# A change to a kernel

A Trainium2 kernel in raw Bass. Each change is traced through the code before it is run; then its result is given, and at the end why.

## The inputs

From the reference program:

~~~python
D_MODEL = 1024
BATCH = 1
SEQ = 512
DEPTH = 2
N_A_LAYERS = DEPTH // 2
N_B_LAYERS = DEPTH - N_A_LAYERS
EPS = 1e-6
A_HEADS = 8
A_DK = 128
A_DV = 256
A_QK_W = A_HEADS * A_DK
A_V_W = A_HEADS * A_DV
A_CONV_CH = 2 * A_QK_W + A_V_W
A_IN_W = A_CONV_CH + A_V_W + 2 * A_HEADS
CONV_W = 4
CHUNK = 64
B_Q_HEADS = 32
B_KV_HEADS = 4
B_GROUP = B_Q_HEADS // B_KV_HEADS
B_HD = 64
B_W = B_Q_HEADS * B_HD
B_KV_W = B_KV_HEADS * B_HD
WINDOW = 128
BLOCK = 128
N_BUCKETS = 32
MAX_DIST = 128
N_MIXERS = 2
POOL_WINDOWS = (2, 4, 8, 16)
N_POOL_GROUPS = len(POOL_WINDOWS)
POOL_GROUP_DIM = D_MODEL // N_POOL_GROUPS
CONV_KERNEL = 31
D_FF = ((8 * D_MODEL // 3 + 255) // 256) * 256
RMS_EPS = 1e-6
LN_EPS = 1e-5
FFN_RESIDUAL_WEIGHT = 0.5
N_POOL_LAYERS = len(range(0, DEPTH, N_MIXERS))
N_CONV_LAYERS = len(range(1, DEPTH, N_MIXERS))
_drawn_inputs = setup_inputs
def setup_inputs(seed=0):
    out = dict(first_inputs(seed))
    for name, value in second_inputs(seed + 1).items():
        if name != "x":
            out[name + "_2"] = value
    return out
def setup_inputs(seed=0):
    import zlib
    import numpy as np
    out = dict(_drawn_inputs(seed))
    spreads = {}
    factors = {'a_norm': 2.756,
     'a_o_gain': 4.891,
     'kv_norm': 8.0,
     'k_gain': 8.0,
     'b_norm': 8.0,
     'b_q_gain': 8.0,
     'b_sinks': 64.0,
     'pool_b_2': 200.0,
     'conv_b_pw1_2': 200.0,
     'conv_b_dw_2': 200.0,
     'conv_ln_b_2': 200.0,
     'conv_b_pw2_2': 200.0,
     'norm_g_2': 8.0,
     'ffn_w_in_2': 4.272,
     'ffn_w_out_2': 4.262,
     'pool_w_2': 2.956,
     'pool_scale_2': 32.184,
     'conv_w_pw1_2': 35.339,
     'conv_w_dw_2': 35.662,
     'conv_ln_g_2': 64.0,
     'conv_w_pw2_2': 26.998}
    for name, (base, spread) in spreads.items():
        noise = np.random.default_rng([zlib.crc32(name.encode()), seed]).standard_normal(out[name].shape)
        drawn = base * np.exp(spread * noise) if base else spread * noise
        out[name] = __import__('jax').numpy.asarray(drawn.astype(out[name].dtype))
    for name, factor in factors.items():
        out[name] = (out[name] * factor).astype(out[name].dtype)
    return out
~~~

## The kernel

This version passes the check below. Parts that the changes do not touch are left out, as marked.

~~~python
import math
from contextlib import ExitStack
import numpy as np
import concourse.bass as bass
from concourse import mybir
F32 = mybir.dt.float32
F32R = mybir.dt.float32r
ACT = mybir.ActivationFunctionType
ALU = mybir.AluOpType
P = 128
D = 1024
T = 512
KC = D // P
TC = T // P
A_HEADS, A_DK, A_DV, TAPS = 8, 128, 256, 4
# ... lines 16 to 19 left out
B_HEADS, B_KV, B_HD = 32, 4, 64
# ... lines 21 to 23 left out
FF = 2816
FF_STEPS = FF // 256
# ... lines 26 to 28 left out
POOL_PAD = 8
# ... lines 30 to 34 left out
A_TILES = "IIII" + A_BODY * (A_PAIRS - 1) + "IIOO"
# ... lines 36 to 38 left out
TILES = A_TILES + "II" + B_TILES
T_KV = len(A_TILES)
T_B = T_KV + 2
T_FF = [len(TILES)]
TILES += FF_TILES
T_POOL = len(TILES)
# ... lines 45 to 49 left out
T_PW1 = len(TILES)
TILES += "I" * 8
T_PW2 = len(TILES)
# ... lines 53 to 56 left out
CHUNK_CREDIT, SPLIT_CREDIT, IN_CREDIT, OUT_CREDIT = 1, 2, 4, 8
def chunks_before(t):
    return sum(CHUNKS[k] for k in TILES[:t])
def in_before(t):
# ... lines 61 to 65 left out
def at(f, t, i, period):
    return f(t) if i is None else i * (f(t + period) - f(t)) + f(t)
class Marks:
    def __init__(self, sem, names):
        self.sem, self.names = sem, names
# ... lines 71 to 82 left out
    def before(self, eng, name, i=0):
        eng.wait_ge(self.sem, i * self.n + (self.pos[name] + 1))
# ... lines 85 to 92 left out
PARAMS = {}
# ... lines 94 to 99 left out
        PARAMS[name] = row
# ... lines 101 to 104 left out
        PARAMS[name] = row
        row += n
_place()
def build(nc, x, a_norm, a_w_in, a_conv, a_A_log, a_dt_bias, a_o_gain, a_w_out, kv_norm, w_kv,
# ... lines 109 to 112 left out
    with ctx:
        def sb(name, shape, dt=F32, into=ctx):
            return into.enter_context(nc.sbuf_tensor(name, shape, dt))
        def sem(name):
            return ctx.enter_context(nc.semaphore(name))
        xT = sb("xT", [P, KC, T])
        h_hi = sb("h_hi", [P, KC, T], F32R)
        h_lo = sb("h_lo", [P, KC, T], F32R)
# ... lines 121 to 125 left out
        cols = sb("cols", [P, 5 * P])
        ident = sb("ident", [P, P])
        ones = sb("ones", [P, P])
# ... lines 129 to 133 left out
        eps = sb("eps", [P, 4])
        tok = sb("tok", [P, 16])
# ... lines 136 to 139 left out
        a_dt = sb("a_dt", [P, A_HEADS])
        wab_raw = sb("wab_raw", [P, KC, 16])
# ... lines 142 to 147 stand in the diff
            n_rb = sb("n_rb", [P, T], into=s)
            n_rstd = sb("n_rstd", [P, T], into=s)
            n_h = sb("n_h", [P, 2, T], into=s)
# ... lines 151 to 177 left out
        with ExitStack() as s:
# ... lines 179 to 183 left out
            bias_cur = sb("bias_cur", [P, 2, 4, 2 * P], into=s)
# ... lines 185 to 187 left out
            with ExitStack() as s2:
                kvf = sb("kvf", [P, 4, T], into=s2)
                kv_sq = sb("kv_sq", [P, 2, T], into=s2)
                k_tok = sb("k_tok", [P, TC, B_KV, 2, B_HD], into=s2)
# ... lines 192 to 194 left out
            probs_T = sb("probs_T", [P, 2, 2, 4, P], into=s)
        with ExitStack() as s:
# ... lines 197 to 206 stand in the diff
            glu_s = sb("glu_s", [P, 2, T], into=s)
            dw_y = sb("dw_y", [P, KC, T], into=s)
# ... lines 209 to 217 left out
        rel_scratch = nc.dram_tensor("rel_scratch", [B_HEADS, 3 * P], F32, kind="Internal").ap()
        rel_band = bass.AP(tensor=rel_scratch.tensor, offset=0, ap=[[3 * P, B_HEADS], [1, P], [1, 2 * P]])
        ps = ctx.enter_context(nc.psum_tensor("ps", [P, 8, T], F32))
# ... lines 221 to 224 left out
        in_free = sem("in_free")
        out_free = sem("out_free")
# ... lines 227 to 229 left out
        sq_ready, sum_ready, stat_ready = sem("sq_ready"), sem("sum_ready"), sem("stat_ready")
        root_ready, inv_ready, wide_ready, bcast_ready, rstd_ready = (
            sem("root_ready"), sem("inv_ready"), sem("wide_ready"), sem("bcast_ready"), sem("rstd_ready"))
        hf_ready, h_hi_ready, h_ready = sem("hf_ready"), sem("h_hi_ready"), sem("h_ready")
        x_loaded, rows_clear, rows_loaded, small_loaded = (
            sem("x_loaded"), sem("rows_clear"), sem("rows_loaded"), sem("small_loaded"))
        cols_ready, x_ready = sem("cols_ready"), sem("x_ready")
# ... lines 237 to 245 stand in the diff
        out_stored, y_ready, y_pe = sem("out_stored"), sem("y_ready"), sem("y_pe")
        def col(name, k):
            c = PARAMS[name] + k
            return cols[:, c:c + 1]
# ... lines 250 to 253 left out
        def load(sp, t, src, i=None, period=0):
            sp.wait_ge(lo_done, at(lambda u: u - 2 + SPLIT_CREDIT + 1, t, i, period))
# ... lines 256 to 258 left out
        def round_tile(act, t, i=None, period=0):
            act.wait_ge(raw_loaded[t % 2], at(lambda u: 16 * (u // 2 + 1), t, i, period))
            if t >= 2 or i is not None:
                act.wait_ge(chunk_done, at(lambda u: chunks_before(u - 1) + CHUNK_CREDIT, t, i, period))
            nc.scalar.activation(w_hi[:, t % 2], w_raw[:, t % 2], ACT.Copy).then_inc(hi_done, 1)
        def split_tile(dve, t, i=None, period=0):
            dve.wait_ge(hi_done, at(lambda u: u + 1, t, i, period))
            nc.vector.tensor_tensor(w_lo[:, t % 2], w_raw[:, t % 2], w_hi[:, t % 2].bitcast(F32),
                                    ALU.subtract).then_inc(lo_done, 1)
        def arriving(pe, h_from, wh, wl, banks):
            for k in range(KC):
                pe.wait_ge(h_ready, h_from + k + 1)
# ... lines 271 to 277 left out
        def products(dst, terms):
            for k, (wh, wl, xh, xl) in enumerate(terms):
                last = k == len(terms) - 1
                nc.tensor.matmul(dst, wh, xh, start=(k == 0), stop=False)
# ... lines 282 to 288 stand in the diff
            if kind == "I":
                bank = 2 * ((in_before(t) // 2) % 2)
                pe.wait_ge(in_free, at(in_before, t, i, period) + (IN_CREDIT if all_free else IN_CREDIT - 2))
                if h_from is not None:
                    arriving(pe, h_from, wh, wl, (bank, bank + 1))
                    return
                for c in range(2):
                    terms = []
                    for k in range(KC):
# ... lines 298 to 303 stand in the diff
                for n in range(8):
                    pe.wait_ge(out_free, at(out_before, t, i, period) + (n - 4 + OUT_CREDIT + 1))
                    terms = []
                    for k in range(2):
                        w = slice(k * D + n * P, k * D + n * P + P)
                        terms.append((wh[:, w], wl[:, w], a_hi[:, buf, k], a_lo[:, buf, k]))
                    products(ps[:, 4 + n % 4], terms).then_inc(chunk_done, 1)
        def add_chunks(dve, t, ns, i=None, period=0, scale=1.0, bias=None, stat=None):
            for n in ns:
                dve.wait_ge(chunk_done, at(chunks_before, t, i, period) + (n + 1 + CHUNK_CREDIT))
                src = ps[:, 4 + n % 4]
                if bias is not None:
                    ins = nc.vector.scalar_tensor_tensor(xT[:, n], src, col(bias, n), xT[:, n], ALU.add, ALU.add)
                else:
                    ins = nc.vector.scalar_tensor_tensor(xT[:, n], src, scale, xT[:, n], ALU.mult, ALU.add)
                ins.then_inc(out_free, 1)
                if stat is not None and n >= 2:
                    dve_sum(dve, stat, n - 1)
        def wait_chunk(eng, t, c, i=None, period=0):
            eng.wait_ge(chunk_done, at(chunks_before, t, i, period) + (c + 1 + CHUNK_CREDIT))
        def out_added(eng, t, n):
            eng.wait_ge(out_free, out_before(t) + n + 1 + OUT_CREDIT)
        def in_all_free(eng, t, i=None, period=0):
            eng.wait_ge(in_free, at(in_before, t, i, period) + IN_CREDIT)
        def out_all_free(eng, t, i=None, period=0):
            eng.wait_ge(out_free, at(out_before, t, i, period) + OUT_CREDIT)
        def act_squares(act, m, ready, src=None):
            for n in range(KC):
                ready(act, n)
                if n >= 2:
                    act.wait_ge(sum_ready, 7 * m + n - 1)
                elif m and n == 1:
                    act.wait_ge(stat_ready, m)
# ... lines 337 to 361 stand in the diff
            if n > 1:
# ... lines 363 to 368 stand in the diff
                dve.wait_ge(sum_ready, 7 * m + 7)
# ... lines 370 to 389 stand in the diff
                wait_chunk(dve, prev_tile, 1)
            for n in range(KC + 1):
                if n < KC:
                    if n >= 2:
                        dve.wait_ge(h_ready, 8 * q + n - 1)
                    nc.vector.scalar_tensor_tensor(n_h[:, n % 2], xT[:, n], col(*gain(n)), rstd,
                                                   ALU.mult, ALU.mult).then_inc(hf_ready, 1)
                if n >= 1:
                    dve.wait_ge(h_hi_ready, 8 * q + n)
                    nc.vector.tensor_tensor(h_lo[:, n - 1], n_h[:, (n - 1) % 2],
                                            h_hi[:, n - 1].bitcast(F32), ALU.subtract).then_inc(h_ready, 1)
        def act_h(act, q, after={}):
            for n in range(KC):
                act.wait_ge(hf_ready, 8 * q + n + 1)
# ... lines 404 to 409 stand in the diff
        gates_dve = Marks(sem("gates_dve"), ["z", "pos", "u", "um1", "lost", "rinv", "corr", "l2",
                                             "sp", "g", "ncum", "neg", "be"])
        gates_act = Marks(sem("gates_act"), ["abc", "beta", "abs", "exp", "ln", "alog", "cum", "kdec", "last"])
# ... lines 413 to 740 left out
        def act_a(act, i):
            fn = nc.scalar.activation
            last = last_pair(i)
# ... lines 744 to 1000 left out
        NB = 2 * len("IIO")
# ... lines 1002 to 1010 left out
        b_dve = Marks(sem("b_dve"), [f"{x}{pp}" for pp in range(2) for x in
# ... lines 1012 to 1147 left out
        def pe_b(pe, j, pp):
            mm, tr = nc.tensor.matmul, nc.tensor.transpose
            m = lambda name, ins: b_pe.done(f"{name}{pp}", ins)
            last = last_step(j, pp)
# ... lines 1152 to 1232 left out
        def act_b(act, j, pp):
            fn = nc.scalar.activation
            t = T_B + 2 + 3 * pp
            last = last_step(j, pp)
# ... lines 1237 to 1290 left out
        def dve_b(dve, j, pp):
            v = nc.vector
            t = T_B + 2 + 3 * pp
            last = last_step(j, pp)
# ... lines 1295 to 1344 left out
            if not last:
                split_tile(dve, t + 2, j, NB)
            b_pe.wait(dve, f"pv3{pp}", j)
            for c in range(2):
                o = ps[:, 6:8].rearrange("p k (b c q) -> p c k b q", b=2, c=2)[:, c]
                z = zb_gate[:, pp, c].rearrange("p (k b q) -> p k b q", k=2, b=2)
# ... lines 1351 to 1378 stand in the diff
            s = (t - T_FF[f] + 1) // 3
# ... lines 1380 to 1410 stand in the diff
            for d in range(2):
                n = 2 * base + d + 1
# ... lines 1413 to 1428 stand in the diff
                    split_tile(dve, u + 3, i, 6)
# ... lines 1430 to 1463 stand in the diff
                step(pool.affine_select(out=band[:, g], in_=band[:, g], compare_op=ALU.is_ge, fill=0.0,
                                        base=half - POOL_PAD - 1, pattern=[[0, TC], [1, width_]],
                                        channel_multiplier=-1))
                pool.wait_ge(pool_consts, n)
                own = band[:, g, :, POOL_PAD:POOL_PAD + P]
                step(nc.gpsimd.tensor_tensor(own, own, ident[:].rearrange("p (o q) -> p o q", o=1)
                                             .to_broadcast([P, TC, P]), ALU.subtract))
            return n
        POOL_CONSTS = 4 + sum((2 << g) - 1 for g in range(4)) + 4 * (TC + 2)
        def pe_pool(pe, q):
            mm = nc.tensor.matmul
# ... lines 1475 to 1492 stand in the diff
                    src = lambda c: pool_g[:, g, c, (n % 2) * P:(n % 2) * P + P]
                    for c in range(TC):
                        mm(dst[:, c * P:c * P + P], src(c), band[:, g, c, POOL_PAD:POOL_PAD + P],
                           start=c == 0, stop=False)
                    for c in range(TC):
# ... lines 1498 to 1500 left out
                        if c < TC - 1:
                            mm(dst[:, c * P + P:c * P + P + POOL_PAD], src(c), band[:, g, c, POOL_PAD + P:],
                               start=False, stop=False)
                    ins.then_inc(chunk_done, 1)
            pe.wait_ge(lo_done, T_POOL + 1 + SPLIT_CREDIT)
# ... lines 1506 to 1537 stand in the diff
        dw_step = sem("dw_step")
# ... lines 1539 to 1546 left out
        def pe_taps(pe, i=None):
            pe.wait_ge(glu_lo_done, KC // 2 if i is None else i + 1)
            pe.wait_ge(taps_added, KC if i is None else i * 2 + 2)
            for c in range(2):
                pe.wait_ge(diag_ready, 4 * (KC // 2) - 2 + 2 * c if i is None else i * 4 + (2 + 2 * c))
                products(ps[:, 4 + c], [(diag_hi[:, c, j], diag_lo[:, c, j], glu_hi[:, c, j:j + T],
                                         glu_lo[:, c, j:j + T]) for j in range(PE_TAPS)]).then_inc(taps_done, 1)
        def pe_conv(pe, m, q):
# ... lines 1555 to 1567 left out
            for n in range(KC):
                pe.wait_ge(sq_ready, 8 * m + n + 1)
# ... lines 1570 to 1572 left out
                ins.then_inc(sum_ready if n < KC - 1 else stat_ready, 1)
# ... lines 1574 to 1585 left out
        def act_glu(act, base, i=None):
# ... lines 1587 to 1589 left out
            for c in range(2):
                wait_chunk(act, t + 1, c, i, NC)
                act.wait_ge(in_free, at(in_before, t, i, NC) + (2 * c - 2 + IN_CREDIT))
                bias = (col("pw1_b", KC + base + c) if i is None
# ... lines 1594 to 1601 left out
        def act_conv(act, m):
# ... lines 1603 to 1610 left out
            def silu(n):
                ln_dve.wait(act, f"n{n}")
                ln_act.done(f"s{n}", nc.scalar.activation(dw_y[:, n], dw_y[:, n], ACT.Silu, bias=col("ln_b", n),
                                                          scale=col("ln_g", n)))
# ... lines 1615 to 1633 left out
        def dve_glu(dve, base, i=None):
            v, t = nc.vector, T_PW1 + base
            for c in range(2):
# ... lines 1637 to 1640 left out
                bias = col("pw1_b", n) if i is None else cols[:, bass.ds(i * 2 + (PARAMS["pw1_b"] + n), 1)]
# ... lines 1642 to 1644 left out
        def dve_taps(dve, i=None, t=None):
# ... lines 1646 to 1653 left out
            before = KC // 2 - 1
# ... lines 1655 to 1669 left out
        def dve_taps_add(dve, i=None):
            for c in range(2):
                y = dw_y[:, KC - 2 + c:KC - 1 + c] if i is None else dw_y[:, bass.ds(i * 2 + c, 1)]
                done = DW_STEPS - 1 + c
                before = KC // 2 - 1
                dve.wait_ge(dw_step, before * DW_STEPS + done if i is None else i * DW_STEPS + done)
                dve.wait_ge(taps_done, KC + c + 1 if i is None else i * 2 + (c + 3))
                nc.vector.tensor_tensor(y, y, ps[:, 4 + c:5 + c, :], ALU.add).then_inc(taps_added, 1)
        def dve_conv(dve, m):
            v = nc.vector
            dve.wait_ge(glu_hi_done, 1)
            v.tensor_tensor(taps_lo[:].rearrange("p j n -> p (j n)"), tap_rows, taps_hi[:].rearrange("p j n -> p (j n)").bitcast(F32),
                            ALU.subtract).then_inc(taps_split, 2)
# ... lines 1683 to 1702 left out
            dve_pair(dve, T_PW2, dw_y[:, 0:2])
            split_tile(dve, T_PW2 + 1)
            scaled(4)
            scaled(5)
# ... lines 1707 to 1721 stand in the diff
            sp.wait_ge(rows_clear, 1)
            load_rows(sp, 1)
        def over_partitions(v, n):
            return bass.AP(tensor=v.tensor, offset=v.offset, ap=[[0, P], [1, n]])
# ... lines 1726 to 1767 left out
        def gp_setup(pool):
            n = 0
            def step(ins):
                nonlocal n
                n += 1
                ins.then_inc(setup_const, 1)
                pool.wait_ge(setup_const, n)
# ... lines 1775 to 1884 left out
        T_A_END, T_B_END = T_KV, T_FF[0]
        def added(t):
            return lambda e, n: out_added(e, t, n)
        def end_of(f):
            return T_FF[f] + 2 + 3 * (FF_STEPS - 1)
        def gain_of(name, first=0):
            return lambda n: (name, first + n)
        block = ctx.enter_context(nc.Block())
        @block.sync
        def _(sp):
# ... lines 1895 to 1947 left out
            for s in range(4):
                load(sp, T_PW2 + s, rows256(pw2_w[0], slice(256 * s, 256 * s + 256)))
            ff(3)
            sp_output(sp)
        @block.gpsimd
# ... lines 1953 to 1965 stand in the diff
            act_setup(act)
            act_squares(act, 0, lambda e, n: e.wait_ge(x_ready, n + 1))
            act.wait_ge(small_loaded, SMALL)
            nc.scalar.activation(wab_hi[:], wab_raw[:], ACT.Copy).then_inc(wab_round, 1)
            round_tile(act, 0)
# ... lines 1971 to 1981 left out
            act_h(act, 1)
            kv_act.begin(act)
            act_kv(act)
            with act.Fori(0, B_KV - 1) as j:
                for pp in range(2):
# ... lines 1987 to 2012 stand in the diff
            dve_setup(dve)
            dve_rstd(dve, 0, meanwhile=dve_first_tile)
            dve.wait_ge(cols_ready, 1)
            dve_h(dve, 0, 0, gain_of("a_norm"))
# ... lines 2017 to 2019 left out
            dve.wait_ge(h_ready, KC)
# ... lines 2021 to 2023 left out
            gates_act.wait(dve, "last")
# ... lines 2025 to 2028 left out
            dve_h(dve, 1, 1, gain_of("kv_norm"))
            kv_dve.begin(dve)
            dve_kv(dve)
            with dve.Fori(0, B_KV - 1) as j:
                for pp in range(2):
# ... lines 2034 to 2059 stand in the diff
        def _(pe):
            pe_setup(pe)
            pe.wait_ge(cols_ready, 1)
            pe_stat(pe, 0, 0)
# ... lines 2064 to 2071 left out
            pe_stat(pe, 1, T_KV)
            kv_pe.begin(pe)
            pe_kv(pe)
            with pe.Fori(0, B_KV - 1) as j:
                for pp in range(2):
# ... lines 2077 to 2096 stand in the diff
        "k_gain", "rel_bias", "b_norm", "b_w_in", "b_q_gain", "b_sinks", "b_w_out", "norm_g_2", "ffn_w_in_2",
        "ffn_w_out_2", "pool_w_2", "pool_b_2", "pool_scale_2", "conv_w_pw1_2", "conv_b_pw1_2", "conv_w_dw_2",
# ... lines 2099 to 2114 left out
~~~

## The check

Each version is built for the chip and then run in the instruction-level simulator with its race detector on. The run must end, and the outputs must be finite and agree with the reference within bounds. A version can fail by a data race, a semaphore race, a deadlock, NaN or inf, wrong values, a read of memory that it has not written, or a refusal by the build. The simulator fills memory that was never written with NaN and refuses most reads of bytes that still belong to an earlier tile.

## Change 1, to the kernel above

~~~diff
--- before.py
+++ after.py
@@ -142,6 +142,7 @@
         wab_hi = sb("wab_hi", [P, KC, 16], F32R)
         wab_lo = sb("wab_lo", [P, KC, 16], F32R)
         NORM_COLS = 7 * T
+        B_COLS = 15688
         with ExitStack() as s:
             n_sq = sb("n_sq", [P, 2, T], into=s)
             n_sum = sb("n_sum", [P, T], into=s)
@@ -197,10 +198,10 @@
             sb("below_c", [P, NORM_COLS], into=s)
             f_gate = sb("f_gate", [P, 2, T], into=s)
             f_hid = sb("f_hid", [P, 2, T], into=s)
-            inv_cnt = sb("inv_cnt", [P, 4, T + 2 * POOL_PAD], into=s)
+            pool_g = sb("pool_g", [P, 4, TC, 256], into=s)
+            pool_bs = sb("pool_bs", [P, KC], into=s)
+            sb("above_b", [P, B_COLS - 4 * T - 4 * TC * 256 - KC], into=s)
             band = sb("band", [P, 4, TC, P + 2 * POOL_PAD], into=s)
-            pool_g = sb("pool_g", [P, 4, TC, 256], into=s)
-            pool_y = sb("pool_y", [P, 2, T], into=s)
         with ExitStack() as s:
             sb("below_d", [P, NORM_COLS], into=s)
             glu = sb("glu", [P, KC, T + 2 * DW_PAD], into=s)
@@ -237,9 +238,11 @@
         setup_pe, rel_ready, rel_stored = sem("setup_pe"), sem("rel_ready"), sem("rel_stored")
         rel_chain = sem("rel_chain")
         SMALL = 16 * 5
-        FIRST_TILE = {1: T_KV, 3: T_POOL, 4: T_POOL + 1, 5: T_FF[2], 6: T_PW1, 8: T_FF[3]}
+        FIRST_TILE = {1: T_KV, 6: T_PW1}
         LN_STAT = 7
-        COPIED = (1, 3, 7, 9)
+        POOL_STAT = 3
+        COPIED = (1, 2, 4, 5, 7, 8, 9)
+        SPREAD = [m for m in range(10) if m != POOL_STAT]
         junk_ready = sem("junk_ready")
         total_ready = sem("total_ready")
         bias_loaded = [sem("bias_loaded0"), sem("bias_loaded1")]
@@ -282,7 +285,7 @@
                 nc.tensor.matmul(dst, wh, xl, start=False, stop=False)
                 m = nc.tensor.matmul(dst, wl, xh, start=False, stop=last)
             return m
-        def pe_tile(pe, t, i=None, period=0, h_from=None, all_free=False):
+        def pe_tile(pe, t, i=None, period=0, h_from=None, all_free=False, between=None):
             kind, slot = TILES[t], t % 2
             pe.wait_ge(lo_done, at(lambda u: u + 1 + SPLIT_CREDIT, t, i, period))
             wh, wl = w_hi[:, slot], w_lo[:, slot]
@@ -298,6 +301,8 @@
                         w = slice(k * 256 + c * P, k * 256 + c * P + P)
                         terms.append((wh[:, w], wl[:, w], h_hi[:, k], h_lo[:, k]))
                     products(ps[:, bank + c], terms).then_inc(chunk_done, 1)
+                    if c == 0 and between is not None:
+                        between()
             else:
                 pe.wait_ge(pair_ready, at(lambda u: pairs_before(u) + 1, t, i, period))
                 buf = pairs_before(t) % 2
@@ -337,25 +342,27 @@
                 elif m:
                     act.wait_ge(sum_ready, 7 * m)
                 nc.scalar.activation(n_sq[:, n % 2], (xT if src is None else src)[:, n], ACT.Square).then_inc(sq_ready, 1)
-        def pe_stat(pe, m, t):
+        def pe_sums(pe, m, t, bank=6):
             out_all_free(pe, t)
             pe.wait_ge(total_ready, m + 1 if m < LN_STAT else m)
             for c in range(TC):
-                ins = nc.tensor.matmul(ps[:, 6, c:c + 1], n_sum[:, c * P:c * P + P], ones[:, 0:1], start=True, stop=True)
+                ins = nc.tensor.matmul(ps[:, bank, c:c + 1], n_sum[:, c * P:c * P + P], ones[:, 0:1], start=True, stop=True)
             ins.then_inc(stat_ready, 1)
+        def pe_stat(pe, m, t):
+            pe_sums(pe, m, t)
             pe_spread(pe, m)
         def pe_spread(pe, m):
-            pe.wait_ge(wide_ready, m + 1)
+            pe.wait_ge(wide_ready, SPREAD.index(m) + 1)
             for c in range(TC):
                 ins = nc.tensor.matmul(ps[:, 7, c * P:c * P + P], n_rb[:, c * P:c * P + P], ident[:],
                                        start=True, stop=True)
             ins.then_inc(bcast_ready, 1)
-        def act_root(act, m, e=0):
+        def act_root(act, m, e=0, bank=6):
             nc.scalar.activation(table_junk[:], eps[:, 0:1], ACT.Sqrt).then_inc(junk_ready, 1)
             act.wait_ge(stat_ready, m + 1)
             if m:
                 act.wait_ge(inv_ready, m)
-            nc.scalar.activation(tok[:, 0:4], ps[:, 6, 0:4], ACT.Sqrt, bias=eps[:, e:e + 1],
+            nc.scalar.activation(tok[:, 0:4], ps[:, bank, 0:4], ACT.Sqrt, bias=eps[:, e:e + 1],
                                  scale=1.0 / D).then_inc(root_ready, 1)
         def dve_sum(dve, m, n):
             dve.wait_ge(sq_ready, 8 * m + n + 1)
@@ -363,6 +370,21 @@
                 dve.wait_ge(sum_ready, 7 * m + n)
             nc.vector.tensor_tensor(n_sum[:], n_sq[:, 0] if n == 1 else n_sum[:], n_sq[:, n % 2],
                                     ALU.add).then_inc(sum_ready, 2 if n == 1 else 1)
+        def dve_inverse(dve, m):
+            dve.wait_ge(root_ready, m + 1)
+            if m:
+                dve.wait_ge(wide_ready, len([k for k in SPREAD if k < m]))
+            nc.vector.reciprocal(tok[:, 4:8], tok[:, 0:4]).then_inc(inv_ready, 1)
+        def dve_widen(dve, m):
+            dve_inverse(dve, m)
+            dve.wait_ge(inv_ready, m + 1)
+            nc.vector.tensor_copy(n_rb[:].rearrange("p (c q) -> p c q", q=P),
+                                  tok[:, 4:8].rearrange("p (c o) -> p c o", o=1).to_broadcast([P, TC, P])
+                                  ).then_inc(wide_ready, 1)
+        def dve_copied(dve, m):
+            dve.wait_ge(bcast_ready, SPREAD.index(m) + 1)
+            nc.vector.tensor_copy(n_rstd[:], ps[:, 7]).then_inc(rstd_ready, 1)
+            dve.wait_ge(rstd_ready, COPIED.index(m) + 1)
         def dve_rstd(dve, m, copied=False, meanwhile=None):
             if m != LN_STAT:
                 dve.wait_ge(sq_ready, 8 * m + 8)
@@ -370,20 +392,13 @@
                 nc.vector.tensor_tensor(n_sum[:], n_sum[:], n_sq[:, (KC - 1) % 2], ALU.add).then_inc(total_ready, 1)
             if m in FIRST_TILE:
                 split_tile(dve, FIRST_TILE[m])
-            dve.wait_ge(root_ready, m + 1)
-            if m:
-                dve.wait_ge(wide_ready, m)
-            nc.vector.reciprocal(tok[:, 4:8], tok[:, 0:4]).then_inc(inv_ready, 1)
-            dve.wait_ge(inv_ready, m + 1)
-            nc.vector.tensor_copy(n_rb[:].rearrange("p (c q) -> p c q", q=P),
-                                  tok[:, 4:8].rearrange("p (c o) -> p c o", o=1).to_broadcast([P, TC, P])
-                                  ).then_inc(wide_ready, 1)
+            dve_widen(dve, m)
             if meanwhile is not None:
                 meanwhile(dve)
-            dve.wait_ge(bcast_ready, m + 1)
             if copied:
-                nc.vector.tensor_copy(n_rstd[:], ps[:, 7]).then_inc(rstd_ready, 1)
-                dve.wait_ge(rstd_ready, COPIED.index(m) + 1)
+                dve_copied(dve, m)
+            else:
+                dve.wait_ge(bcast_ready, SPREAD.index(m) + 1)
         def dve_h(dve, m, q, gain, prev_tile=None):
             rstd = n_rstd[:] if m in COPIED else ps[:, 7]
             if prev_tile is not None:
@@ -404,6 +419,37 @@
                 nc.scalar.activation(h_hi[:, n], n_h[:, n % 2], ACT.Copy).then_inc(h_hi_ready, 1)
                 if n in after:
                     after[n]()
+        def act_gained(act, m, q, t, gain, last=None):
+            for n in range(KC):
+                out_added(act, t, n)
+                nc.scalar.activation(h_hi[:, n], xT[:, n], ACT.Copy, scale=col(*gain(n))).then_inc(h_hi_ready, 1)
+                if n == KC - 1 and last is not None:
+                    round_tile(act, last)
+                if n >= 2:
+                    act.wait_ge(sum_ready, 7 * m + n - 1)
+                else:
+                    act.wait_ge(stat_ready, m)
+                nc.scalar.activation(n_sq[:, n % 2], xT[:, n], ACT.Square).then_inc(sq_ready, 1)
+        def dve_gained(dve, q, gain, add):
+            for n in range(KC + 1):
+                if n < KC:
+                    add(n)
+                if n >= 1:
+                    dve.wait_ge(h_hi_ready, 8 * q + n)
+                    nc.vector.scalar_tensor_tensor(h_lo[:, n - 1], xT[:, n - 1], col(*gain(n - 1)),
+                                                   h_hi[:, n - 1].bitcast(F32), ALU.mult, ALU.subtract
+                                                   ).then_inc(h_ready, 1)
+        def gp_sums(pool, m):
+            pool.wait_ge(stat_ready, m)
+            for n in range(1, KC):
+                pool.wait_ge(sq_ready, 8 * m + n + 1)
+                if n > 1:
+                    pool.wait_ge(sum_ready, 7 * m + n)
+                ins = nc.gpsimd.tensor_tensor(n_sum[:], n_sq[:, 0] if n == 1 else n_sum[:], n_sq[:, n % 2], ALU.add)
+                if n < KC - 1:
+                    ins.then_inc(sum_ready, 2 if n == 1 else 1)
+                else:
+                    ins.then_inc(total_ready, 1)
         NA = len(A_BODY)
         heads = (0, 1)
         lv = range(1, LEVELS)
@@ -1351,28 +1397,41 @@
                 m(f"gt{c}", v.tensor_tensor(z, z, o, ALU.mult))
             t_out, i = b_out_tile(j, pp)
             dve_pair(dve, t_out, zb_gate[:, pp], i, NB)
-            add_chunks(dve, t_out, range(0, 2), i, NB)
-            if not last:
+            if last:
+                dve_gained(dve, 3, gain_of("norm_g", 0), lambda n: add_chunks(dve, t_out, (n,), i, NB))
+            else:
+                add_chunks(dve, t_out, range(0, 2), i, NB)
                 split_tile(dve, t + 3, j, NB)
-            add_chunks(dve, t_out, range(2, 8), i, NB, stat=2 if last else None)
-        f_silu = sem("f_silu")
-        def pe_ff(pe, f, q):
+                add_chunks(dve, t_out, range(2, 8), i, NB)
+        f_silu, f_gated = sem("f_silu"), sem("f_gated")
+        def pe_ff(pe, f, m, q):
             t = T_FF[f]
             pe_tile(pe, t, h_from=8 * q, all_free=True)
-            pe_tile(pe, t + 1)
+            pe_sums(pe, m, t)
+            pe_tile(pe, t + 1, between=lambda: pe_spread(pe, m))
             with pe.Fori(0, FF_STEPS // 2) as i:
                 for r in range(2):
                     for k in range(3):
-                        pe_tile(pe, t + 2 + 3 * r + k, i, 6, all_free=k == 0)
+                        pe_tile(pe, t + 2 + 3 * r + k, i, 6)
             pe_tile(pe, t + 2 + 3 * (FF_STEPS - 1))
-        def ff_silu(act, t, i=None):
+        def f_count(f, s, c, i=None):
+            n = 2 * (FF_STEPS * f + s) + c + 1
+            return n if i is None else i * 4 + n
+        def ff_silu(act, t, c, i=None):
+            act.wait_ge(in_free, at(in_before, t, i, 6) + (c + 1 + IN_CREDIT))
+            nc.scalar.activation(f_gate[:, c], f_gate[:, c], ACT.Silu).then_inc(f_silu, 1)
+        def gp_gated(pool, f, s, i=None):
             for c in range(2):
-                wait_chunk(act, t, c, i, 6)
-                act.wait_ge(in_free, at(in_before, t, i, 6) + (2 * c - 2 + IN_CREDIT))
-                nc.scalar.activation(f_gate[:, c], ps[:, c], ACT.Silu).then_inc(f_silu, 1)
+                pool.wait_ge(f_silu, f_count(f, s, c, i))
+                nc.gpsimd.tensor_tensor(f_gate[:, c], f_gate[:, c], n_rstd[:], ALU.mult).then_inc(f_gated, 1)
+        def gp_ff(pool, f):
+            gp_gated(pool, f, 0)
+            with pool.Fori(0, FF_STEPS // 2) as i:
+                for r in range(2):
+                    gp_gated(pool, f, 1 + r, i)
         def ff_round(act, f, t, i=None):
             for c in range(2):
-                act.wait_ge(in_free, at(in_before, t, i, 6) + (2 * c + 2 + IN_CREDIT))
+                act.wait_ge(in_free, at(in_before, t, i, 6) + (c + 3 + IN_CREDIT))
                 buf = a_buf(f, t)
                 nc.scalar.activation(a_hi[:, buf, c], f_hid[:, c], ACT.Copy).then_inc(a_hi_ready, 1)
         def a_tile(f, t):
@@ -1380,31 +1439,35 @@
             return T_FF[f] + 4 + 3 * s if s < FF_STEPS - 1 else T_FF[f] + 2 + 3 * (FF_STEPS - 1)
         def a_buf(f, t):
             return pairs_before(a_tile(f, t)) % 2
-        def act_ff(act, f):
+        def act_ff(act, f, m):
             t = T_FF[f]
-            round_tile(act, t + 1)
+            act_root(act, m)
             round_tile(act, t + 2)
-            ff_silu(act, t)
+            for c in range(2):
+                ff_silu(act, t, c)
             ff_round(act, f, t)
             with act.Fori(0, FF_STEPS // 2) as i:
                 for r in range(2):
                     u = t + 2 + 3 * r
                     round_tile(act, u + 1, i, 6)
+                    ff_silu(act, u, 0, i)
                     round_tile(act, u + 2, i, 6)
-                    ff_silu(act, u, i)
+                    ff_silu(act, u, 1, i)
                     round_tile(act, u + 3, i, 6)
                     ff_round(act, f, u, i)
             end = t + 2 + 3 * (FF_STEPS - 1)
             if end + 1 < len(TILES):
                 round_tile(act, end + 1)
+        def ff_scale(dve, t, c, i=None):
+            wait_chunk(dve, t, c, i, 6)
+            nc.vector.tensor_tensor(f_gate[:, c], ps[:, c], n_rstd[:], ALU.mult).then_inc(in_free, 1)
         def ff_product(dve, f, t, s, i=None):
             n = pairs_before(a_tile(f, t))
             dve.wait_ge(pair_ready, n if i is None else i * 2 + n)
             for c in range(2):
                 wait_chunk(dve, t + 1, c, i, 6)
-                dve.wait_ge(f_silu, (2 * (FF_STEPS * f + s) + c + 1) if i is None
-                            else i * 4 + (2 * (FF_STEPS * f + s) + c + 1))
-                nc.vector.tensor_tensor(f_hid[:, c], f_gate[:, c], ps[:, 2 + c], ALU.mult).then_inc(in_free, 2)
+                dve.wait_ge(f_gated, f_count(f, s, c, i))
+                nc.vector.tensor_tensor(f_hid[:, c], f_gate[:, c], ps[:, 2 + c], ALU.mult).then_inc(in_free, 1)
         def ff_pair(dve, f, t, i=None):
             u = a_tile(f, t)
             base, buf = pairs_before(u), pairs_before(u) % 2
@@ -1413,16 +1476,22 @@
                 dve.wait_ge(a_hi_ready, n if i is None else i * 4 + n)
                 ins = nc.vector.tensor_tensor(a_lo[:, buf, d], f_hid[:, d], a_hi[:, buf, d].bitcast(F32), ALU.subtract)
             ins.then_inc(pair_ready, 1)
-        def dve_ff(dve, f):
+        def dve_ff(dve, f, m, ending):
             t = T_FF[f]
             split_tile(dve, t + 1)
+            dve_widen(dve, m)
             split_tile(dve, t + 2)
+            dve_copied(dve, m)
+            for c in range(2):
+                ff_scale(dve, t, c)
             ff_product(dve, f, t, 0)
             ff_pair(dve, f, t)
             with dve.Fori(0, FF_STEPS // 2) as i:
                 for r in range(2):
                     u = t + 2 + 3 * r
                     split_tile(dve, u + 1, i, 6)
+                    ff_scale(dve, u, 0, i)
+                    ff_scale(dve, u, 1, i)
                     split_tile(dve, u + 2, i, 6)
                     ff_product(dve, f, u, 1 + r, i)
                     add_chunks(dve, u + 2, range(0, 2), i, 6, scale=0.5)
@@ -1430,34 +1499,40 @@
                     add_chunks(dve, u + 2, range(2, 4), i, 6, scale=0.5)
                     ff_pair(dve, f, u, i)
                     add_chunks(dve, u + 2, range(4, 8), i, 6, scale=0.5)
-            end = t + 2 + 3 * (FF_STEPS - 1)
-            add_chunks(dve, end, range(0, 2), scale=0.5)
-            add_chunks(dve, end, range(2, 8), scale=0.5, stat=(3, 5, 6, 9)[f])
-        pool_step = sem("pool_step")
+            ending(t + 2 + 3 * (FF_STEPS - 1))
+        def dve_ff_next(dve, q, gain):
+            def ending(end):
+                split_tile(dve, end + 1)
+                dve_gained(dve, q, gain, lambda n: add_chunks(dve, end, (n,), scale=0.5))
+            return ending
+        def dve_ff_stat(dve, m):
+            def ending(end):
+                add_chunks(dve, end, range(0, 8), scale=0.5, stat=m)
+            return ending
+        pool_step, pool_biased = sem("pool_step"), sem("pool_biased")
+        POOL_BANK = (0, 2, 6, 0)
         pool_consts = sem("pool_consts")
         pool_g_made, pool_g_out = sem("pool_g_made"), sem("pool_g_out")
         def gp_pool_consts(pool):
-            pool.wait_ge(sq_ready, 8 * 2 + 8)
             n = 0
             def step(ins):
                 nonlocal n
                 n += 1
                 ins.then_inc(pool_consts, 1)
                 return n
+            inv_cnt = n_h[:].rearrange("p u t -> p (u t)")[:, 0:T + 2 * POOL_PAD]
+            width_ = P + 2 * POOL_PAD
             for g in range(4):
-                step(pool.memset(inv_cnt[:, g], 1.0 / (2 << g)))
-            pool.wait_ge(pool_consts, n)
-            for g in range(4):
+                step(pool.memset(inv_cnt, 1.0 / (2 << g)))
+                pool.wait_ge(pool_consts, n)
                 w = 2 << g
                 for x in [*range(w // 2), *range(T - w // 2 + 1, T)]:
                     count = min(x + w // 2, T) - max(x - w // 2, 0)
-                    step(pool.memset(inv_cnt[:, g, POOL_PAD + x:POOL_PAD + x + 1], 1.0 / count))
-            pool.wait_ge(pool_consts, n)
-            width_ = P + 2 * POOL_PAD
-            for g in range(4):
+                    step(pool.memset(inv_cnt[:, POOL_PAD + x:POOL_PAD + x + 1], 1.0 / count))
+                pool.wait_ge(pool_consts, n)
                 half = 1 << g
                 for c in range(TC):
-                    step(pool.affine_select(out=band[:, g, c], in_=inv_cnt[:, g, c * P:c * P + width_],
+                    step(pool.affine_select(out=band[:, g, c], in_=inv_cnt[:, c * P:c * P + width_],
                                             compare_op=ALU.is_ge, fill=0.0, base=POOL_PAD + half,
                                             pattern=[[-1, width_]], channel_multiplier=1))
                 pool.wait_ge(pool_consts, n)
@@ -1475,18 +1550,18 @@
             wh, wl = w_hi[:, T_POOL % 2], w_lo[:, T_POOL % 2]
             def by_matrix(g):
                 pe.wait_ge(h_ready, 8 * q + 2 * g + 2)
-                if g >= 2:
-                    pe.wait_ge(pool_g_out, g - 1)
+                if g == 3:
+                    pe.wait_ge(pool_g_out, 1)
                 for c in range(TC):
                     t = slice(c * P, c * P + P)
                     terms = []
                     for k in (2 * g, 2 * g + 1):
                         w = slice(k * 256, k * 256 + 256)
                         terms.append((h_hi[:, k, t], h_lo[:, k, t], wh[:, w], wl[:, w]))
-                    ins = products(ps[:, 2 * (g % 2) + c // 2, (c % 2) * 256:(c % 2) * 256 + 256], terms)
+                    ins = products(ps[:, POOL_BANK[g] + c // 2, (c % 2) * 256:(c % 2) * 256 + 256], terms)
                 ins.then_inc(pool_g_made, 1)
             def pooled(g):
-                pe.wait_ge(pool_g_out, g + 1)
+                pe.wait_ge(pool_g_out, (1, 3, 3, 4)[g])
                 for n in (2 * g, 2 * g + 1):
                     pe.wait_ge(out_free, out_before(T_POOL) + (n - 4 + OUT_CREDIT + 1))
                     dst = ps[:, 4 + n % 4]
@@ -1506,32 +1581,43 @@
             in_all_free(pe, T_POOL)
             by_matrix(0)
             by_matrix(1)
+            out_all_free(pe, T_POOL)
+            by_matrix(2)
+            pe_sums(pe, POOL_STAT, T_POOL, bank=4)
             pe.wait_ge(pool_consts, POOL_CONSTS)
             pooled(0)
-            by_matrix(2)
+            by_matrix(3)
             pooled(1)
-            by_matrix(3)
             pooled(2)
             pooled(3)
         def act_pool_out(act, g):
             act.wait_ge(pool_g_made, g + 1)
-            nc.scalar.activation(pool_g[:, g].rearrange("p c n -> p (c n)"),
-                                 ps[:, 2 * (g % 2):2 * (g % 2) + 2].rearrange("p k t -> p (k t)"),
-                                 ACT.Copy).then_inc(pool_g_out, 1)
+            act.wait_ge(inv_ready, POOL_STAT + 1)
+            for c in range(TC):
+                b = POOL_BANK[g] + c // 2
+                ins = nc.scalar.activation(pool_g[:, g, c], ps[:, b, (c % 2) * 256:(c % 2) * 256 + 256],
+                                           ACT.Copy, scale=tok[:, 4 + c:5 + c])
+            ins.then_inc(pool_g_out, 1)
         def act_pool(act, q):
-            act_h(act, q, {3: lambda: act_pool_out(act, 0), 5: lambda: act_pool_out(act, 1),
-                           7: lambda: act_pool_out(act, 2)})
-            act_pool_out(act, 3)
-        def dve_pool(dve):
+            act_root(act, POOL_STAT, bank=4)
+            for g in range(4):
+                act_pool_out(act, g)
+                for n in (2 * g, 2 * g + 1):
+                    act.wait_ge(pool_step, 1)
+                    act.wait_ge(h_ready, 8 * q + n + 1)
+                    nc.scalar.activation(xT[:, n], xT[:, n], ACT.Identity, bias=pool_bs[:, n:n + 1]).then_inc(pool_biased, 1)
+        def dve_pool(dve, q, gain):
             v = nc.vector
-            for n in range(8):
+            b, c = PARAMS["pool_b"], PARAMS["pool_scale"]
+            v.tensor_tensor(pool_bs[:], cols[:, b:b + KC], cols[:, c:c + KC], ALU.mult).then_inc(pool_step, 1)
+            dve_inverse(dve, POOL_STAT)
+            split_tile(dve, T_POOL + 1)
+            def add(n):
                 wait_chunk(dve, T_POOL, n)
-                v.tensor_scalar(pool_y[:, n % 2], ps[:, 4 + n % 4], col("pool_b", n), col("pool_scale", n),
-                                ALU.add, ALU.mult).then_inc(pool_step, 1)
-                dve.wait_ge(pool_step, n + 1)
-                v.tensor_tensor(xT[:, n], xT[:, n], pool_y[:, n % 2], ALU.add).then_inc(out_free, 1)
-                if n >= 2:
-                    dve_sum(dve, 4, n - 1)
+                dve.wait_ge(pool_biased, n + 1)
+                v.scalar_tensor_tensor(xT[:, n], ps[:, 4 + n % 4], col("pool_scale", n), xT[:, n], ALU.mult,
+                                       ALU.add).then_inc(out_free, 1)
+            dve_gained(dve, q, gain, add)
         NC = 2
         glu_act = sem("glu_act")
         glu_pad = sem("glu_pad")
@@ -1707,15 +1793,14 @@
             dve_pair(dve, T_PW2 + 1, dw_y[:, 2:4])
             scaled(6)
             scaled(7)
-            bias = lambda s: "pw2_b" if s == 3 else None
-            for s in range(4):
-                add_chunks(dve, T_PW2 + s, range(0 if s == 0 else 2, 8), bias=bias(s), stat=8 if s == 3 else None)
-                if s < 3:
-                    add_chunks(dve, T_PW2 + s + 1, range(0, 2), bias=bias(s + 1))
+            for s in range(3):
+                add_chunks(dve, T_PW2 + s, range(0 if s == 0 else 2, 8))
                 if s < 2:
+                    add_chunks(dve, T_PW2 + s + 1, range(0, 2))
                     dve_pair(dve, T_PW2 + s + 2, dw_y[:, 2 * s + 4:2 * s + 6])
-                if s < 2:
                     split_tile(dve, T_PW2 + s + 2)
+            split_tile(dve, T_FF[3])
+            dve_gained(dve, 8, gain_of("norm_g", 5 * KC), lambda n: add_chunks(dve, T_PW2 + 3, (n,), bias="pw2_b"))
         def sp_setup(sp):
             for q in range(TC):
                 sp.dma_start(x_tok[:, q], x[0, q * P:q * P + P, :]).then_inc(x_loaded, 16)
@@ -1953,13 +2038,26 @@
         def _(pool):
             assert gp_setup(pool) == SETUP_CONSTS
             gp_relative(pool)
-            with pool.Fori(0, B_KV) as j:
+            def bias_load(j, pp):
+                b_dve.before(pool, f"add3{pp}", j)
+                pool.dma_start(bias_cur[:, pp], rel_band[bass.ds(j * 8 + 4 * pp, 4)].rearrange("h q s -> q h s")
+                               ).then_inc(bias_loaded[pp], 16)
+            for pp in range(2):
+                bias_load(0, pp)
+            assert gp_pool_consts(pool) == POOL_CONSTS
+            with pool.Fori(1, B_KV) as j:
                 for pp in range(2):
-                    b_dve.before(pool, f"add3{pp}", j)
-                    pool.dma_start(bias_cur[:, pp], rel_band[bass.ds(j * 8 + 4 * pp, 4)].rearrange("h q s -> q h s")
-                                   ).then_inc(bias_loaded[pp], 16)
-            assert gp_pool_consts(pool) == POOL_CONSTS
+                    bias_load(j, pp)
+            gp_sums(pool, 2)
+            gp_ff(pool, 0)
+            gp_sums(pool, POOL_STAT)
+            gp_sums(pool, 4)
+            gp_ff(pool, 1)
+            gp_sums(pool, 5)
+            gp_ff(pool, 2)
             gp_taps(pool)
+            gp_sums(pool, 8)
+            gp_ff(pool, 3)
         @block.scalar
         def _(act):
             act_loads(act)
@@ -1987,26 +2085,23 @@
                     act_b(act, j, pp)
             for pp in range(2):
                 act_b(act, B_KV - 1, pp)
-            def norm(m, q, t):
-                act_squares(act, m, added(t))
-                act_root(act, m)
-                if q is not None:
-                    act_h(act, q)
-            norm(2, 3, T_B_END - 1)
-            act_ff(act, 0)
-            norm(3, None, end_of(0))
+            act_gained(act, 2, 3, T_B_END - 1, gain_of("norm_g", 0), last=T_FF[0] + 1)
+            act_ff(act, 0, 2)
+            act_gained(act, POOL_STAT, 4, end_of(0), gain_of("norm_g", KC), last=T_POOL + 1)
             act_pool(act, 4)
-            round_tile(act, T_POOL + 1)
-            norm(4, 5, T_POOL)
-            act_ff(act, 1)
-            norm(5, 6, end_of(1))
-            act_ff(act, 2)
-            norm(6, 7, end_of(2))
+            act_gained(act, 4, 5, T_POOL, gain_of("norm_g", 2 * KC), last=T_FF[1] + 1)
+            act_ff(act, 1, 4)
+            act_gained(act, 5, 6, end_of(1), gain_of("norm_g", 3 * KC), last=T_FF[2] + 1)
+            act_ff(act, 2, 5)
+            act_squares(act, 6, added(end_of(2)))
+            act_root(act, 6)
+            act_h(act, 7)
             ln_act.begin(act)
             act_conv(act, 7)
-            norm(8, 8, T_PW2 + 3)
-            act_ff(act, 3)
-            norm(9, None, end_of(3))
+            act_gained(act, 8, 8, T_PW2 + 3, gain_of("norm_g", 5 * KC), last=T_FF[3] + 1)
+            act_ff(act, 3, 8)
+            act_squares(act, 9, added(end_of(3)))
+            act_root(act, 9)
             act_output(act)
         @block.vector
         def _(dve):
@@ -2034,26 +2129,16 @@
                     dve_b(dve, j, pp)
             for pp in range(2):
                 dve_b(dve, B_KV - 1, pp)
-            dve_rstd(dve, 2)
-            dve_h(dve, 2, 3, gain_of("norm_g", 0))
-            dve_ff(dve, 0)
-            dve_rstd(dve, 3, copied=True)
-            dve_h(dve, 3, 4, gain_of("norm_g", KC))
-            dve_pool(dve)
-            dve_rstd(dve, 4)
-            dve_h(dve, 4, 5, gain_of("norm_g", 2 * KC))
-            dve_ff(dve, 1)
-            dve_rstd(dve, 5)
-            dve_h(dve, 5, 6, gain_of("norm_g", 3 * KC))
-            dve_ff(dve, 2)
+            dve_ff(dve, 0, 2, dve_ff_next(dve, 4, gain_of("norm_g", KC)))
+            dve_pool(dve, 5, gain_of("norm_g", 2 * KC))
+            dve_ff(dve, 1, 4, dve_ff_next(dve, 6, gain_of("norm_g", 3 * KC)))
+            dve_ff(dve, 2, 5, dve_ff_stat(dve, 6))
             dve_rstd(dve, 6)
             dve_h(dve, 6, 7, gain_of("norm_g", 4 * KC))
             ln_dve.begin(dve)
             dve.sem_inc(taps_added, 2)
             dve_conv(dve, 7)
-            dve_rstd(dve, 8)
-            dve_h(dve, 8, 8, gain_of("norm_g", 5 * KC))
-            dve_ff(dve, 3)
+            dve_ff(dve, 3, 8, dve_ff_stat(dve, 9))
             dve_rstd(dve, 9, copied=True)
             dve_output(dve, 9)
         @block.tensor
@@ -2077,20 +2162,15 @@
                     pe_b(pe, j, pp)
             for pp in range(2):
                 pe_b(pe, B_KV - 1, pp)
-            pe_stat(pe, 2, T_FF[0])
-            pe_ff(pe, 0, 3)
-            pe_stat(pe, 3, T_POOL)
+            pe_ff(pe, 0, 2, 3)
             pe_pool(pe, 4)
-            pe_stat(pe, 4, T_POOL + 1)
-            pe_ff(pe, 1, 5)
-            pe_stat(pe, 5, T_FF[2])
-            pe_ff(pe, 2, 6)
+            pe_ff(pe, 1, 4, 5)
+            pe_ff(pe, 2, 5, 6)
             pe_stat(pe, 6, T_PW1)
             ln_pe.begin(pe)
             pe.sem_inc(taps_done, 2)
             pe_conv(pe, 7, 7)
-            pe_stat(pe, 8, T_FF[3])
-            pe_ff(pe, 3, 8)
+            pe_ff(pe, 3, 8, 8)
             pe_stat(pe, 9, len(TILES))
             pe_output(pe)
 _INS = ["x", "a_norm", "a_w_in", "a_conv", "a_A_log", "a_dt_bias", "a_o_gain", "a_w_out", "kv_norm", "w_kv",
~~~

### Trace

1. The hunks, in order.
- `B_COLS = 15688` is added. Scope C becomes `f_gate`, `f_hid`, `pool_g`, `pool_bs`, a filler, then `band`. `inv_cnt` and `pool_y` go.
- `FIRST_TILE`, `COPIED`, `POOL_STAT` and `SPREAD` change. `pe_tile` gains `between`.
- `pe_stat` splits into `pe_sums` and `pe_spread`. `wide_ready` and `bcast_ready` are indexed by `SPREAD`. `dve_rstd` splits likewise.
- `act_gained`, `dve_gained` and `gp_sums` are new and touch `h_hi`, `h_lo`, `n_sq`, `n_sum`, `h_hi_ready`, `h_ready`, `sq_ready`, `sum_ready` and `total_ready`.
- The FF moves rstd after the matmul: `ff_scale`, `ff_silu`, `gp_gated`, with `in_free` incremented once per read.
- The pool layer gets `POOL_BANK`, the per-token scale `tok[:, 4 + c]` and `pool_bs`. Its constants use `n_h` as scratch.
- The conv tail uses `dve_gained`. The engine programs are rewired.

2. Space. Filler: 15688 - 2048 - 4096 - 8 = 9536 columns, so `band` starts 15688 columns after `NORM_COLS`. `band` takes 4·4·144 = 2304 columns. Most of scopes B and D is left out, so neither the total nor the claim that B ends at 15688 can be formed here.

3. Does `inv_cnt` in `n_h` collide with a norm? It needs 528 of the 1024 columns. Pool first waits in `bias_load` on `b_dve.before(pool, "add31", 0)`, a mark in the attention body, which follows `dve_h(dve, 1, 1, ...)` on DVE. Any further use of `n_h` before attention is in left-out lines. The next printed user is `dve_h(dve, 6, 7, ...)`, far after `pool_consts`.

4. `gp_sums`, m=2. n=1 needs `sq_ready` 18 and adds 2 to `sum_ready`, giving 16. n=2 waits for 16. n=6 brings 21, n=7 waits for 21 and increments `total_ready` to 3, which `pe_sums` wants. `act_gained` at n=2 overwrites `n_sq[0]` and waits for 15, which is met only by the jump to 16. At n=3 it waits for 16, which also covers the read of `n_sq[1]`. `n_sum` reuse is guarded by `stat_ready` m. These counts close.

5. FF banks. For f=0, tile t fills a gate bank pair and t+1 the up pair. `ff_scale` c raises `in_free` by one each, and `ff_product` by one each, four per step as before (2+2). `ff_silu` waits for c+1, so it follows the scale that wrote `f_gate[:, c]`. `ff_round` waits for c+3, after product c. `gp_gated` waits for `f_silu` 2(11f+s)+c+1, and `ff_product` waits for the same count of `f_gated`. Algebraically silu(g·r)·r·u is the former product. The next `ff_scale` writes `f_gate` only after DVE's own product, whose finish also gates `f_hid` rounding and `pair_ready`. Middle trip i=2, r=0, s=5: the count is 2·1+1+8 = 11, which is 2·5+1.

6. Spread. For m=2 `SPREAD.index` is 2, so PE waits for `wide_ready` 3. For m=4 the index is 3, wait 4, since m=3 never widens. `dve_inverse` at m=4 waits for 3 and finds 3. Bank 7 is then read by `dve_copied`; the first O product needs `pair_ready`, which DVE issues after `rstd_ready` was waited for.

7. Pool layer. `by_matrix(2)` writes banks 6 and 7; `pooled(1)` writes banks 6 and 7 after `pool_g_out` 3, when they have been read. `pe_sums(..., bank=4)` is read by the root, and `pooled(0)` overwrites bank 4 only after `pool_g_out` 1, which follows `inv_ready` 4. `by_matrix(3)` reuses banks 0 and 1 after `pool_g_out` 1. Is `h_hi[:, 6]` overwritten by `act_gained(act, 4, 5, ...)` before `by_matrix(3)` reads it? It waits for output 6, made in `pooled(3)`, after `by_matrix(3)` on PE. The Trainium skill's TensorE page says matmuls complete in program order, so that order holds.

8. The bias. ACT adds `pool_bs` to `xT[:, n]` after `h_ready` 8·4+n+1, so after DVE's `h_lo` read, and DVE adds after `pool_biased` n+1. (y+b)·s equals y·s + b·s.

9. Removed calls and the counts that went with them. `dve_h` incremented three semaphores: `hf_ready` (8 per call), and through ACT and DVE `h_hi_ready` and `h_ready`. The calls removed are q=3, 4, 5, 6 and 8. `act_gained` and `dve_gained` still supply `h_hi_ready` and `h_ready`. Does anything supply `hf_ready`?
In `dve_gained` the increments are `h_ready` and those of `add`, which raise `out_free`. In `act_gained` they are `h_hi_ready` and `sq_ready`. None touches `hf_ready`.

10. Its remaining consumer with a high q is `act_h(act, 7)`, whose line is `act.wait_ge(hf_ready, 8 * q + n + 1)`, unchanged. At n=0 it demands 57. In the old program q=0 to 6 had supplied 56, and the first `n_h` write of q=7 made 57. Now q=3, 4, 5 and 6 give nothing, so q=0, 1 and 2 leave 24. (The q=2 call is in left-out lines, and the old count fixes it at 8.)

11. DVE at q=7: n=0 writes `n_h[:, 0]`, giving 25. n=1 writes `n_h[:, 1]`, giving 26, then executes `dve.wait_ge(h_hi_ready, 8 * q + n)`, which is 57. `h_hi_ready` stands at 56 after `act_gained` q=6, and only ACT can raise it, in `act_h(act, 7)`. ACT sits at `hf_ready` 57 with 26 available. Neither engine proceeds. PE waits for `h_ready` 57 in the PW1 tile. Even the full q=7 supply would reach only 32.

12. Could a credit be hidden? The printed DVE program between `dve_ff(dve, 2, 5, ...)` and `dve_h(dve, 6, 7, ...)` holds only `dve_rstd(dve, 6)`, with no `sem_inc` of `hf_ready`. Unchanged lines cannot add the missing 32 without having already loosened the old waits by as much.

13. Weighing. The checked bank reuse, sums and counts close. Left-out layout leaves some doubt about space and about `band` overlapping other scopes. The stranded `hf_ready` count is certain on every schedule: ACT and DVE should wait on each other at the conv layer's norm. The forecast is a deadlock.

Verdict before the run: it deadlocks (chance of passing: 3 in 100).

### Result

The version deadlocked.

~~~text
DeadlockException: Deadlock detected!
simulate(): machine quiescent with 60 timeline(s) still parked — deadlock:
  core 0 I-12336: parked on SemWait { wait: SyncWait { sync_type: semaphore, id: 120, ant_name: Some("h_ready"), wait_mode: sem_ge_imm, wait_value: Some(57), wait_reg: None }, receive_overhead_ns: 29 }
  core 0 I-12355
~~~

## Trying a fix

Steps 10 and 11 found this fault: the parked wait for `h_ready` 57 is the one named there, behind ACT's `hf_ready` 57. The printed message is cut at its second timeline. The repair needs `act_h` to count only norms that `dve_h` still runs: 0, 1, 2, 7.

~~~diff
--- before.py
+++ after.py
@@ -243,4 +243,5 @@
         POOL_STAT = 3
         COPIED = (1, 2, 4, 5, 7, 8, 9)
+        NORMED = (0, 1, 2, 7)
         SPREAD = [m for m in range(10) if m != POOL_STAT]
         junk_ready = sem("junk_ready")
@@ -416,5 +417,5 @@
         def act_h(act, q, after={}):
             for n in range(KC):
-                act.wait_ge(hf_ready, 8 * q + n + 1)
+                act.wait_ge(hf_ready, 8 * NORMED.index(q) + n + 1)
                 nc.scalar.activation(h_hi[:, n], n_h[:, n % 2], ACT.Copy).then_inc(h_hi_ready, 1)
                 if n in after:
~~~

At q=7 the index is 3, so ACT waits for 25 to 32, exactly what DVE supplies; q=0 to 2 keep their counts. No storage changes. The conv layer and last FF now run for the first time: the printed counts close there (`total_ready` 8 and 9, `wide_ready` 8 and 9 if the left-out LN code widens once). The main risk is likely `gp_taps` or scope D's layout in left-out lines, so a pass is favoured but not certain. Chance of passing: 70 in 100.

The patched version passed the check.

The run confirms that the recounted `hf_ready` threshold lets the conv layer and the last FF finish with correct outputs; the patched version was not run on a chip. The patch cures the fault and gives up no part of the change. That q=2 belongs in `NORMED` was inferred from left-out lines. Another place would be DVE: 32 added to `hf_ready` before `dve_h(dve, 6, 7, ...)`, at the price of increments that mark no data.

## Why change 1 failed

The deciding rule comes from the code: a wait's threshold must be reachable from the increments issued. Before the change, `dve_h` ran for every q, so a threshold written as a formula in q matched the supply. A chip would hang too: the Trainium skill's page on debugging hangs lists unsatisfiable semaphore waits as a cause.

The trace in hindsight. The forecast was right, and steps 9 to 11 decided it; their recounts hold. Step 9's list for `act_gained` leaves out `hi_done`, which its `round_tile` call raises; its answer on `hf_ready` stands. Step 10 inferred the q=2 call from left-out lines; the pass with `NORMED = (0, 1, 2, 7)` agrees with it. Step 12 argued that no unseen credit exists, which the deadlock bears out. Steps 2 and 3 left the layout and earlier `n_h` users open; the repair touches neither, and the patched version's pass settles them for the simulator only. Step 3 also reads the wait of `bias_load(0, pp)` as a mark that the attention body has made, but that load fetches the bias for trip 0 itself. The wait is therefore likely met by a starting credit in left-out lines, and the order after `dve_h(dve, 1, 1, ...)` was not shown.

To carry over. When a change replaces some calls of a helper that raises a semaphore, list every semaphore the old helper raised and recompute each remaining wait on one of them, whether its threshold is a constant or a formula in the call number.
